# Sparse attention block followed by a SwiGLU feed-forward layer, float32

A Trainium2 kernel in raw Bass, and a series of changes to it. Each change is traced through the code, then its result is given.

The kernel runs an attention block and then a SwiGLU feed-forward layer over 512 rows. Most matmul operands are split into a high part that ACT copies and a low part that DVE subtracts, and PE adds three products of the parts in PSUM. In the feed-forward part a slab has 16 gate and up units "g" and 14 down units "d": slab 0 runs UPS, slabs 1 to 10 run MIXED (1 to 8 in a loop of four pairs), and slab 11 runs DOWNS. Feed-forward weights arrive on SP's queue, units pass through the four-deep rings `wh` and `wl`, and the down products use seven-product sums of weight blocks, which DVE adds from PSUM into `x2`. Counting semaphores such as `lo_ready`, `units_used`, `m_hi`, `m_lo`, `m_sums` and `y_added` order the engines, and `Own` orders DVE behind its own results through `vector_done`.

## The kernel

This version passes the check below. Parts that the changes do not touch are left out, as marked.

~~~python
import concourse.bass as bass
from concourse import mybir
from contextlib import ExitStack
P = 128
S, D = 512, 2048
HEADS, GROUPS, DH = 16, 4, 128
REP = HEADS // GROUPS
CMP_LEN, CMP_STRIDE = 32, 16
N_CMP = (S - CMP_LEN) // CMP_STRIDE + 1
CPAD = 32
SEL_BLOCK, N_SELECT, WINDOW = 64, 16, 512
D_FF = 5632
EPS = 1e-6
MASKED = -2.0 ** 100
FLOOR = -2.0 ** 66
TT = S // P
KD = D // P
QCOL = 0
KVCOL = [HEADS * DH + n * GROUPS * DH for n in range(6)]
GATECOL = HEADS * DH + 6 * GROUPS * DH
NG = 3 * HEADS
UNIT = 1024
RAW, RING = 2, 4
CMP_UNITS = 13
# ... lines 25 to 27 left out
F0 = B0 + 8
SLABS = D_FF // 512
G_UNITS, QUAD, DOWN = 16, 7, 14
TURN = G_UNITS + DOWN
UPS = [("g", j) for j in range(G_UNITS)]
MIXED = [("g", 0), ("g", 1), ("d", 0), ("d", 1)] \
    + [e for r in range(6) for e in (("g", 2 + r), ("d", 2 + 2 * r), ("d", 3 + 2 * r))] + UPS[8:]
DOWNS = [("d", j) for j in range(DOWN)]
PAIRS = (SLABS - 3) // 2
T3_DONE, T1_DONE, T2_DONE, T4_DONE = 1, 2, 3, 4
S1, S2, S3, N4, M0A, M1A, M1B = range(7)
LEFT = [M0A, M1A, S2, S1, S3, N4, M1B]
LAST = GROUPS - 1
OWN = LAST * REP
STEPS = REP * 2 * TT
HEAD_FILL = [0, 1, 2, 3]
FILL_P = [[4, 5, 6], [7], [], [8], [9], [], [10], [11], [12], [13], [14], [15], [], [], [16], [17],
          [18], [19], [20], [21], [22, 23], [], [24], [25], [26], [], [27], [28], [], [], [29], [30]]
TAIL_P = [31]
FILL_A = [[4, 5], []] + [[h + 6 * c for h in half] for c in range(6) for half in ([6, 7], [8, 9], [10, 11], [])] \
    + [[42], [43], [], [], [44], [45]]
TAIL_A, END_A = [46], 47
V_AT, K_AT, Q_AT = (next(i for i, f in enumerate(FILL_P) if u in f) for u in (7, 15, 23))
# ... lines 51 to 54 left out
def nsa_swiglu_block(nc, x, mix_g, ffn_g, w_in, b_gate, q_g, k_g, cmp_pos, cmp_w1, cmp_b1, cmp_w2,
                     w_out, w_gate, w_up, w_down, out):
    f32, f32r, bf16 = mybir.dt.float32, mybir.dt.float32r, mybir.dt.bfloat16
    ACT, ALU, AX = mybir.ActivationFunctionType, mybir.AluOpType, mybir.AxisListType
    NC4 = N_CMP * GROUPS
    ctx = ExitStack()
    with ctx:
        def sb(name, shape, dt=f32):
            return ctx.enter_context(nc.sbuf_tensor(name, shape, dt))
        def over(name, shape, at, dt=f32):
            return nc.alloc_sbuf_tensor_at(name, shape, dt, offset=at)
        def sem(name):
            return ctx.enter_context(nc.semaphore(name))
# ... lines 68 to 77 left out
        CB = [P, CMP_STRIDE, S // CMP_STRIDE + 2, GROUPS]
# ... lines 79 to 89 left out
        PT_AT = [0, 3, 6, 4]
# ... lines 91 to 121 left out
        ps = ctx.enter_context(nc.psum_tensor("ps", [P, 8, S], f32))
        def bank(b):
            return ps[:, b, :]
# ... lines 125 to 128 left out
        raw_loaded = [sem(f"raw_loaded{i}") for i in range(RAW)]
        hi_ready, lo_ready, units_used = sem("hi_ready"), sem("lo_ready"), sem("units_used")
        zeroed, consts_ready, ident16_ready = sem("zeroed"), sem("consts_ready"), sem("ident16_ready")
        vector_done = sem("vector_done")
# ... lines 133 to 146 left out
        trc_done, ptc_hi, ptc_ready = sem("trc_done"), sem("ptc_hi"), sem("ptc_ready")
        s_done, nb_ready, exp_done, p_ready = sem("s_done"), sem("nb_ready"), sem("exp_done"), sem("p_ready")
        tr_done, pt_hi, pt_lo, pv_done, o_ready = (sem(n) for n in ("tr_done", "pt_hi", "pt_lo", "pv_done", "o_ready"))
        ot_hi, ot_lo, own_hi, own_lo = sem("ot_hi"), sem("ot_lo"), sem("own_hi"), sem("own_lo")
        x2a_added, x2b_added, x2_sq = sem("x2a_added"), sem("x2b_added"), sem("x2_sq")
        h2_ready, h2T_banks, h2T_hi, h2T_lo = sem("h2_ready"), sem("h2T_banks"), sem("h2T_hi"), sem("h2T_lo")
        r2_den, r2_root, r2_diag, rb_done = sem("r2_den"), sem("r2_root"), sem("r2_diag"), sem("rb_done")
        gs_ready, silu_done, m_ready, m_hi, m_lo = (sem(n) for n in ("gs_ready", "silu_done", "m_ready", "m_hi", "m_lo"))
        down_loaded = [sem(f"down_loaded{i}") for i in range(4)]
        sums_ready, m_sums = sem("sums_ready"), sem("m_sums")
        y_added, stored = sem("y_added"), sem("stored")
        w_in_v = w_in[0].rearrange("(q k p) c -> q p k c", k=4, p=P)
        w_in_8 = w_in[0].rearrange("(q k p) c -> q p k c", k=8, p=P)
        w_gate_v = w_gate[0].rearrange("(q k p) c -> q p k c", k=4, p=P)
        w_up_v = w_up[0].rearrange("(q k p) c -> q p k c", k=4, p=P)
        w1_v = cmp_w1[0].rearrange("t (j l p) c -> t j p l c", l=8, p=P)
        w_out_v = w_out[0].rearrange("(q k p) c -> q p k c", k=4, p=P)
        w_down_v = w_down[0].rearrange("(s b c p) n -> c p s b n", b=2, c=2, p=P)
        def wait(eng, s, base, per=0, i=0):
            eng.wait_ge(s, i * per + base if per else base)
        def ended(halves):
            return [w // 2 for w in halves if w % 2]
        class Own:
            def __init__(self, eng):
                self.eng, self.base, self.local, self.per, self.i = eng, 0, 0, 0, 0
            def done(self, ins):
                ins.then_inc(vector_done, 1)
                self.local += 1
            def settle(self):
                wait(self.eng, vector_done, self.base + self.local, self.per, self.i)
            def enter(self, i, per):
                self.base += self.local
                self.local, self.per, self.i = 0, per, i
            def leave(self, turns):
                assert self.local == self.per, (self.local, self.per)
                self.base += turns * self.per
                self.local, self.per, self.i = 0, 0, 0
        H_BANKS = [0, 1, 2, 3, 4, 5, 6, 7, 2, 3, 4, 5, 6, 7, 2, 3]
        def proj_bank(p, part):
            return 2 if isinstance(p, int) and p == 0 and part % 2 == 0 else 6
        def pt_tiles(i, pt):
            t, bk = i % TT, bank(4 + i % 2)
            if t < TT - 1:
                return [(pt[:, t:t + 3 * t + 1:3, :], bk[:, 0:(t + 1) * P].rearrange("p (k c) -> p k c", c=P))]
            return [(pt[:, t:t + 7:3, :], bk[:, 0:t * P].rearrange("p (k c) -> p k c", c=P)),
                    (pt[:, PT_AT[t] + t, :], bk[:, t * P:(t + 1) * P])]
        def down_bank(j):
            return 4 + 2 * ((j // QUAD + j % QUAD) % 2)
        def operands_at(order, j):
            if order is DOWNS or order is UPS or j == G_UNITS - 1:
                return ("g", j)
            return ("d", DOWN - 1)
        block = ctx.enter_context(nc.Block())
        @block.sync
        def _(sp):
            def unit(n, halves, per=0, i=0):
                if n >= RAW:
                    wait(sp, lo_ready, n - RAW + 1, per, i)
                for dst, src in halves:
                    sp.dma_start(dst, src).then_inc(raw_loaded[n % RAW], 16)
            def k_halves(n, src, k):
                dst = raw[:, n % RAW, :].rearrange("p (k c) -> p k c", k=k)
                return [(dst[:, a:a + k // 2, :], src[:, a:a + k // 2, :]) for a in (0, k // 2)]
            def column_halves(n, src_a, src_b):
                dst = raw[:, n % RAW, :].rearrange("p (k c) -> p k c", k=4)
                return [(dst[:, :, 0:P], src_a), (dst[:, :, P:2 * P], src_b)]
# ... lines 213 to 223 left out
            for t in range(TT):
                sp.dma_start(x_rows[:, t, :], x[0, t * P:(t + 1) * P, :]).then_inc(x_loaded[t], 16)
                if t == 0:
                    sp.dma_start(gain_row[:, :], mix_g.to_broadcast([P, D])).then_inc(gain_loaded, 16)
            for ty in range(2):
                n = ty * CMP_UNITS
# ... lines 230 to 237 left out
            group_units(P0, 0, 0, 0)
            with sp.Fori(0, LAST) as g:
                group_units(P0 + P_UNITS, P_UNITS, g, g + 1)
            for c in range(8):
                for q in range(3):
                    n = A0 + 3 * c + q
                    unit(n, k_halves(n, w_out_v[q][:, :, c * 256:(c + 1) * 256], 4))
            for c in range(8):
                unit(B0 + c, k_halves(B0 + c, w_out_v[3][:, :, c * 256:(c + 1) * 256], 4))
            def up_unit(n, s, i, j):
                b, q, w = j // 8, j % 8 // 2, (w_gate_v, w_up_v)[j % 2]
                src = w[q][:, :, bass.ds(i * 1024 + s * 512 + b * 256, 256)]
                for dst, half in k_halves(n, src, 4):
                    sp.dma_start(dst, half).then_inc(raw_loaded[n % RAW], 16)
            def down_block(r, s, i, quad):
                c, col = r // 2, quad * 1024 + r % 2 * 512
                for b in range(2):
                    src = w_down_v[c][:, bass.ds(i * 2 + s, 1), b, col:col + 512].rearrange("p s n -> p (s n)")
                    sp.dma_start(down[:, r, b * 512:(b + 1) * 512], src).then_inc(down_loaded[r], 16)
            def ffn_loads(order, n0, s, i):
                for p, (kind, j) in enumerate(order):
                    if kind == "g":
                        if s < SLABS - 1 or j + RAW < G_UNITS:
                            wait(sp, lo_ready, n0 + p + 1, 2 * TURN, i)
                            up_unit(F0 + j, s + (j + RAW) // G_UNITS, i, (j + RAW) % G_UNITS)
                        if ("d", 0) not in order and j == 12:
                            sp.wait_ge(rb_done, 1)
                            for r in (0, 2, 1, 3):
                                down_block(r, 0, 0, 0)
                        continue
                    quad, o = j // QUAD, j % QUAD
                    if o in (2, 3, 5, 6) and (s < SLABS or quad == 0):
                        wait(sp, lo_ready, n0 + p + 1, 2 * TURN, i)
                        down_block({2: 0, 3: 1, 5: 3, 6: 2}[o], s - 1 + quad, i, 1 - quad)
            for j in range(RAW):
                sp.wait_ge(lo_ready, F0 + j - RAW + 1)
                up_unit(F0 + j, 0, 0, j)
            ffn_loads(UPS, F0, 0, 0)
            with sp.Fori(0, PAIRS) as i:
                for h in range(2):
                    ffn_loads(MIXED, F0 + G_UNITS + h * TURN, 1 + h, i)
            for s in (SLABS - 2, SLABS - 1):
                ffn_loads(MIXED, F0 + G_UNITS + (s - 1) * TURN, s, 0)
            ffn_loads(DOWNS, F0 + G_UNITS + (SLABS - 1) * TURN, SLABS, 0)
            out_v = out[0].rearrange("(t p) d -> p t d", p=P)
            for quad in range(2):
                for done, row, half in ((2, 0, 0), (5, 2, 1), (6, 0, 1), (7, 2, 0)):
                    at = (slice(None), slice(row, row + 2), slice(quad * 1024 + half * 512, quad * 1024 + half * 512 + 512))
                    sp.wait_ge(y_added, (SLABS - 1) * DOWN + quad * QUAD + done)
                    sp.dma_start(out_v[at], x2[at]).then_inc(stored, 16)
            sp.wait_ge(stored, 128)
        @block.gpsimd
        def _(pool):
            pool.dma_start(rows[0:64, :], cmp_pos[0].rearrange("t l d -> (t l) d")).then_inc(rows_loaded, 16)
            pool.dma_start(rows[64:66, :], cmp_b1[0]).then_inc(rows_loaded, 16)
            pool.dma_start(rows[66:67, :], q_g).then_inc(rows_loaded, 16)
            pool.dma_start(rows[67:70, :], k_g[0]).then_inc(rows_loaded, 16)
            pool.memset(ident[:, :], 0.0).then_inc(zeroed, 1)
            pool.memset(causal[:, :], 0.0).then_inc(zeroed, 1)
            pool.memset(causal_cmp[:, :, :], 0.0).then_inc(zeroed, 1)
            pool.memset(inv128[:, :], 1.0 / P).then_inc(zeroed, 1)
            pool.memset(neg_half[:, :], -0.5).then_inc(zeroed, 1)
            pool.memset(kch[:, :, :].bitcast(f32), 0.0).then_inc(zeroed, 1)
            pool.memset(kcl[:, :, :].bitcast(f32), 0.0).then_inc(zeroed, 1)
            pool.memset(hdn3[:, :, :, N_CMP:], 0.0).then_inc(zeroed, 1)
            pool.wait_ge(zeroed, 8)
            pool.affine_select(out=ident[:, :], in_=ident[:, :], compare_op=ALU.not_equal, fill=1.0, base=0,
                               pattern=[[-1, P]], channel_multiplier=1).then_inc(consts_ready, 1)
            pool.affine_select(out=causal[:, :], in_=causal[:, :], compare_op=ALU.is_ge, fill=MASKED, base=0,
                               pattern=[[-1, P]], channel_multiplier=1).then_inc(consts_ready, 1)
            pool.affine_select(out=causal_cmp[:, :, :], in_=causal_cmp[:, :, :], compare_op=ALU.is_ge,
                               fill=MASKED, base=-(CMP_LEN - 1), pattern=[[P, TT], [-CMP_STRIDE, CPAD]],
                               channel_multiplier=1).then_inc(consts_ready, 1)
            pool.dma_start(bgate[:, :], b_gate.to_broadcast([P, NG])).then_inc(bgate_loaded, 16)
            pool.dma_start(w2[:, :, :], cmp_w2[0].rearrange("t p d -> p t d")).then_inc(w2_loaded, 16)
            def inverse_root(ap, done):
                n, m = ap.shape
                pool.tensor_tensor(ap, ap, neg_half[0:n, 0:1].to_broadcast([n, m]), ALU.pow).then_inc(done, 1)
            for t in range(TT):
                pool.wait_ge(rms_den, t + 1)
                inverse_root(rr[:, t:t + 1], rms_root)
            pool.wait_ge(kc_den, 1)
            inverse_root(krr[0:NC4, 0:1], kc_root)
            def group_roots(p):
                wait(pool, k_den, 1, 1, p)
                inverse_root(krr[:, :], k_root)
                for b in range(2):
                    wait(pool, q_den, b + 1, 2, p)
                    inverse_root(rqn[:, b * 2 * TT:(b + 1) * 2 * TT], rqn_ready)
            group_roots(0)
            with pool.Fori(0, LAST) as g:
                group_roots(g + 1)
            for t in range(TT):
                if t < OWN // TT:
                    pool.wait_ge(ot_lo, 2 * t + 2)
                pool.dma_start(x2[:, t, :], x[0, t * P:(t + 1) * P, :]).then_inc(x2_loaded, 16)
            pool.dma_start(gain_row[:, :], ffn_g.to_broadcast([P, D])).then_inc(gain2_loaded, 16)
            pool.wait_ge(r2_den, 1)
            inverse_root(rr[:, :], r2_root)
        @block.scalar
        def _(act):
            def copy(dst, src):
                return nc.scalar.activation(dst, src, ACT.Copy)
            def square(dst, src):
                return nc.scalar.activation(dst, src, ACT.Square)
            def split(n, per=0, i=0):
                wait(act, raw_loaded[n % RAW], 32 * (n // RAW + 1), 32 * per // RAW, i)
                if n >= RING:
                    wait(act, units_used, n - RING + 1, per, i)
                copy(wh[:, n % RING, :], raw[:, n % RAW, :]).then_inc(hi_ready, 1)
            def sum_squares(t):
                act.wait_ge(x_loaded[t], 16)
                if t >= 2:
                    act.wait_ge(ss_done, t - 1)
                nc.scalar.activation(x_sq[:, t % 2, :], x_rows[:, t, :], ACT.Square,
                                     accum_out=ss[:, t:t + 1]).then_inc(ss_done, 1)
            def hidden_columns(t):
                for q in range(4):
                    act.wait_ge(hT_banks, 4 * t + q + 1)
                    copy(hTh[:, 4 * q:4 * q + 4, t * P:(t + 1) * P],
                         bank(H_BANKS[4 * t + q]).rearrange("p (k c) -> p k c", k=4)).then_inc(hT_hi, 1)
# ... lines 359 to 400 left out
            def values_out(per, i, p):
                wait(act, units_used, P0 + 4, per, i)
                for b in range(2):
                    copy(vst[:, b, :], bank(proj_bank(p, 0) + b)).then_inc(vst_ready, 1)
            def keys_out(per, i, p):
                wait(act, units_used, P0 + 8, per, i)
                for b in range(2):
                    square(sq[:, b, :], bank(proj_bank(p, 1) + b)).then_inc(ksq_ready, 1)
# ... lines 409 to 418 left out
            def keys_split(p):
                wait(act, k_norm, 2, 2, p)
                copy(kh[:, :, :], kst[:, :, :]).then_inc(k_hi, 1)
            def values_split(p):
                wait(act, vst_ready, 2, 2, p)
                copy(vh[:, :, :].rearrange("p t c -> p (t c)"), vst[:, :, :].rearrange("p a s -> p (a s)"))\
                    .then_inc(v_hi, 1)
# ... lines 426 to 444 left out
            def attention(g, fill, tail, last):
                def compressed_exp():
                    wait(act, cs_ready, 1, 1, g)
                    nc.scalar.activation(pc[:, :, :], pc[:, :, :], ACT.Exp).then_inc(c_exp, 1)
# ... lines 449 to 469 left out
                def first_out(q):
                    copy(hTh[:, 2 * q:2 * q + 2, :], ot[:, 2 * q:2 * q + 2, :]).then_inc(ot_hi, 1)
                def after(j):
                    ends = () if last else (V_AT, K_AT, Q_AT)
                    return ([] if j in ends else ended(fill[j])) + (ended(fill[j - 1]) if j - 1 in ends else [])
                def splits(units):
                    for u in units:
                        if last:
                            split(A0 + u + RING)
                        else:
                            split(P0 + P_UNITS + u + RING, P_UNITS, g)
# ... lines 481 to 514 left out
                head_out(REP - 1)
                splits(ended(tail + [END_A] if last else tail))
                if not last:
                    values_split(g + 1)
            with act.Fori(0, LAST) as g:
                attention(g, FILL_P, TAIL_P, False)
            attention(LAST, FILL_A, TAIL_A, True)
            def hidden_part(c):
                for kk in range(4):
                    act.wait_ge(h2T_banks, 4 * c + kk + 1)
                    copy(hTh[:, 4 * c + kk, :], bank(kk + 4 * (c == 3))).then_inc(h2T_hi, 1)
            for c in range(4):
# ... lines 527 to 530 left out
                for t in range(TT):
                    act.wait_ge(x2b_added, 4 * c + 4)
                    if c or t:
                        act.wait_ge(x2_sq, 4 * c + t)
                    nc.scalar.activation(pbuf[:, 0, :], x2[:, t, c * 512:(c + 1) * 512], ACT.Square,
                                         accum_out=ss[:, 4 * c + t:4 * c + t + 1]).then_inc(x2_sq, 1)
            def up_split(n, s, i, j):
                r = F0 + s * G_UNITS + j
                wait(act, raw_loaded[r % RAW], 32 * (r // RAW + 1), 64 * G_UNITS // RAW, i)
                wait(act, units_used, n - RING + 1, 2 * TURN, i)
                copy(wh[:, n % RING, :], raw[:, r % RAW, :]).then_inc(hi_ready, 1)
            def down_split(n, s, i, j):
                turn, o = 2 * (s - 1) + j // QUAD, j % QUAD
                if o in (0, 1, 5):
                    r = (0, 2, 0, 0, 0, 3)[o]
                    wait(act, down_loaded[r], 32 * (turn + 1), 128, i)
                    src = down[:, r, :]
                else:
                    src, done = {2: (down[:, 0, :], T2_DONE), 3: (down[:, 1, :], T1_DONE), 4: (t3[:, :], T3_DONE),
                                 6: (down[:, 2, :], T4_DONE)}[o]
                    wait(act, sums_ready, 4 * turn + done, 16, i)
                wait(act, units_used, n - RING + 1, 2 * TURN, i)
                copy(wh[:, n % RING, :], src).then_inc(hi_ready, 1)
            def slab(order, after, n0, s, i):
                ahead = [(s, e) for e in order] + [(s + 1, e) for e in after]
                for p, (kind, j) in enumerate(order):
                    if s == 0 and j == 1:
                        hidden_part(3)
                    if kind == "g" and j in (6, 14):
                        wait(act, gs_ready, 2 * s + j // 8 + 1, 4, i)
                        nc.scalar.activation(ffn_work[:, 0:2, :], ffn_work[:, 0:2, :], ACT.Silu).then_inc(silu_done, 1)
                    for b in range(2):
                        if (kind, j) == operands_at(order, 8 * b + 7):
                            wait(act, m_ready, 2 * s + b + 1, 4, i)
                            wait(act, units_used, n0 + p + 1, 2 * TURN, i)
                            copy(opsh[:, b, M0A, :], ffn_work[:, 2, 0:256]).then_inc(m_hi, 1)
                            copy(opsh[:, b, M1A:M1B + 1, :].rearrange("p o c -> p (o c)"), ffn_work[:, 3, :]).then_inc(m_hi, 1)
                            wait(act, m_sums, 2 * s + b + 1, 4, i)
                            copy(opsh[:, b, S1:N4 + 1, :].rearrange("p o c -> p (o c)"),
                                 ffn_work[:, 0:2, :].rearrange("p a c -> p (a c)")).then_inc(m_hi, 1)
                    if p + RING < len(ahead):
                        turn, (what, unit) = ahead[p + RING]
                        (up_split if what == "g" else down_split)(n0 + p + RING, turn, i, unit)
            slab(UPS, MIXED[:RING], F0, 0, 0)
            with act.Fori(0, PAIRS) as i:
                for h in range(2):
                    slab(MIXED, MIXED[:RING], F0 + G_UNITS + h * TURN, 1 + h, i)
            slab(MIXED, MIXED[:RING], F0 + G_UNITS + (SLABS - 3) * TURN, SLABS - 2, 0)
            slab(MIXED, DOWNS[:RING], F0 + G_UNITS + (SLABS - 2) * TURN, SLABS - 1, 0)
            slab(DOWNS, [], F0 + G_UNITS + (SLABS - 1) * TURN, SLABS, 0)
        @block.vector
        def _(dve):
            own = Own(dve)
            def lo(dst, src, hi, done):
                nc.vector.tensor_tensor(dst, src, hi.bitcast(f32), ALU.subtract).then_inc(done, 1)
            def split(n, per=0, i=0):
                wait(dve, hi_ready, n + 1, per, i)
                lo(wl[:, n % RING, :], raw[:, n % RAW, :], wh[:, n % RING, :], lo_ready)
            dve.wait_ge(consts_ready, 1)
            nc.vector.tensor_copy(ident16[:, :], ident[:, :]).then_inc(ident16_ready, 1)
# ... lines 591 to 599 left out
            def hidden_columns(t):
                for q in range(4):
                    dve.wait_ge(hT_hi, 4 * t + q + 1)
                    at = (slice(None), slice(4 * q, 4 * q + 4), slice(t * P, (t + 1) * P))
                    lo(hTl[at], bank(H_BANKS[4 * t + q]).rearrange("p (k c) -> p k c", k=4), hTh[at], hT_lo)
# ... lines 605 to 616 left out
            for ty in range(2):
                for j in range(CMP_UNITS):
# ... lines 619 to 660 left out
                    if j == CMP_UNITS - 1:
# ... lines 662 to 665 left out
                        nc.vector.tensor_tensor(hb[:, ty:ty + 1], bank(4)[:, S // 4:S // 4 + 1], hb[:, ty:ty + 1],
                                                ALU.add).then_inc(hb_ready, 1)
            def keys_out(p):
                for b in range(2):
                    wait(dve, ksq_ready, b + 1, 2, p)
                    nc.vector.tensor_scalar(kst[:, b, :], bank(proj_bank(p, 1) + b), gains[:, 1 + b:2 + b], None, ALU.mult)\
                        .then_inc(kst_ready, 1)
            def keys_den(p):
                wait(dve, ksum_done, 1, 1, p)
                nc.vector.tensor_scalar(krr[:, :], bank(0)[:, 0:8], EPS, P ** -2.0, ALU.add, ALU.mult)\
                    .then_inc(k_den, 1)
            def keys_diag(p):
                wait(dve, k_root, 1, 1, p)
                for j in range(8):
                    last = nc.vector.tensor_scalar(diag[:, j, :], ident[:, :], krr[:, j:j + 1], None, ALU.mult)
                last.then_inc(kdiag_ready, 1)
            def keys_norm(p, b):
                wait(dve, kst_ready, 2, 2, p)
                wait(dve, kb_done, b + 1, 2, p)
                nc.vector.tensor_tensor(kst[:, b, :], kst[:, b, :], bank(0), ALU.mult).then_inc(k_norm, 1)
            def queries_out(p, h0):
                for h in (h0, h0 + 1):
                    wait(dve, qsq_ready, h + 1, 4, p)
                    lo(ql[:, h, :], bank(proj_bank(p, 2 + h0 // 2) + h - h0), qh[:, h, :], q_lo)
            def queries_den(p, h0):
                wait(dve, qsum_done, h0 // 2 + 1, 2, p)
                at = slice(h0 * TT, (h0 + 2) * TT)
                nc.vector.tensor_scalar(rqn[:, at], bank(0)[:, at], EPS, float(DH), ALU.add, ALU.mult)\
                    .then_inc(q_den, 1)
            def keys_split(p):
                wait(dve, k_hi, 1, 1, p)
                lo(kl[:, :, :], kst[:, :, :], kh[:, :, :], k_lo)
            def values_split(p):
                wait(dve, v_hi, 1, 1, p)
                lo(vl[:, :, :].rearrange("p t c -> p (t c)"), vst[:, :, :].rearrange("p a s -> p (a s)"),
                   vh[:, :, :].rearrange("p t c -> p (t c)"), v_lo)
            for u in range(P_UNITS):
# ... lines 703 to 722 left out
                if u == 2:
                    dve.wait_ge(gates_done, 1)
                    dve.wait_ge(bgate_loaded, 16)
                    nc.vector.tensor_tensor(gates[:, :, :], bank(4).rearrange("p (t c) -> p t c", t=TT)[:, :, P - NG:P],
                                            bgate[:, :].rearrange("p (a c) -> p a c", a=1).to_broadcast([P, TT, NG]),
                                            ALU.add).then_inc(gate_arg, 1)
                if u == 3:
                    dve.wait_ge(gate_exp, 1)
# ... lines 731 to 738 left out
            def attention(g, fill, tail, last):
# ... lines 740 to 748 left out
                def first_out(q):
                    dve.wait_ge(ot_hi, q + 1)
                    lo(hTl[:, 2 * q:2 * q + 2, :], ot[:, 2 * q:2 * q + 2, :], hTh[:, 2 * q:2 * q + 2, :], ot_lo)
                def after(j):
                    ends = () if last else (V_AT, K_AT, Q_AT)
                    return ([] if j in ends else ended(fill[j])) + (ended(fill[j - 1]) if j - 1 in ends else [])
                def splits(units):
                    for u in units:
                        if last and u % 3 == 2:
# ... lines 758 to 760 left out
                            for b in range(2):
                                at = x2[:, 2 * b:2 * b + 2, u // 3 * 256:(u // 3 + 1) * 256]
                                nc.vector.tensor_tensor(at, at, bank(6 + b).rearrange("p (t c) -> p t c", t=2),
                                                        ALU.add).then_inc(x2a_added, 1)
                        if last:
                            split(A0 + u + RING)
# ... lines 767 to 774 left out
                def each(ap):
                    return ap.rearrange("p (i a) -> p i a", a=1).to_broadcast([P, REP * TT, CPAD])
# ... lines 777 to 833 left out
                def pt_part(i):
                    wait(dve, pt_hi, i + 1, STEPS, g)
                    for (dst, src), (hi, _) in zip(pt_tiles(i, ptl), pt_tiles(i, pth)):
                        last_ = nc.vector.tensor_tensor(dst, src, hi.bitcast(f32), ALU.subtract)
                    last_.then_inc(pt_lo, 1)
# ... lines 839 to 895 left out
            def hidden_part(c):
                for kk in range(4):
                    dve.wait_ge(h2T_hi, 4 * c + kk + 1)
                    lo(hTl[:, 4 * c + kk, :], bank(kk + 4 * (c == 3)), hTh[:, 4 * c + kk, :], h2T_lo)
            for c in range(4):
                for half in range(2):
                    u = 2 * c + half
                    dve.wait_ge(units_used, B0 + u + 1)
                    for b in range(2):
                        at = x2[:, 2 * b:2 * b + 2, u * 256:(u + 1) * 256]
                        nc.vector.tensor_tensor(at, at, bank(4 + 2 * half + b).rearrange("p (t c) -> p t c", t=2),
                                                ALU.add).then_inc(x2b_added, 1)
                    if half == 0:
                        split(B0 + u + RING)
# ... lines 910 to 921 left out
            own.done(nc.vector.reduce_sum(rr[:, :], ss[:, :].rearrange("p (c t) -> p t c", t=TT), axis=AX.X))
            own.settle()
            own.done(nc.vector.tensor_scalar(rr[:, :], rr[:, :], 1.0 / D, EPS, ALU.mult, ALU.add))
            own.settle()
            nc.vector.tensor_scalar(rr[:, :], rr[:, :], P ** -2.0, None, ALU.mult).then_inc(r2_den, 1)
            dve.wait_ge(r2_root, 1)
            for t in range(TT):
                last = nc.vector.tensor_scalar(diag[:, t, :], ident[:, :], rr[:, t:t + 1], None, ALU.mult)
            last.then_inc(r2_diag, 1)
            def up_split(n, s, i, j):
                wait(dve, hi_ready, n + 1, 2 * TURN, i)
                lo(wl[:, n % RING, :], raw[:, (F0 + s * G_UNITS + j) % RAW, :], wh[:, n % RING, :], lo_ready)
            def add(out_, a, b):
                nc.vector.tensor_tensor(out_, a, b, ALU.add).then_inc(sums_ready, 1)
            def down_split(n, s, i, j):
                turn, o = 2 * (s - 1) + j // QUAD, j % QUAD
                if o == 2:
                    wait(dve, sums_ready, 4 * turn + T1_DONE, 16, i)
                    add(down[:, 0, :], down[:, 1, :], down[:, 3, :])
                    wait(dve, sums_ready, 4 * turn + T2_DONE, 16, i)
                    add(down[:, 2, :], down[:, 0, :], down[:, 2, :])
                src = (down[:, 0, :], down[:, 2, :], down[:, 0, :], down[:, 1, :], t3[:, :], down[:, 3, :], down[:, 2, :])[o]
                wait(dve, hi_ready, n + 1, 2 * TURN, i)
                lo(wl[:, n % RING, :], src, wh[:, n % RING, :], lo_ready)
                if o == 1:
                    wait(dve, down_loaded[1], 32 * (turn + 1), 128, i)
                    wait(dve, down_loaded[3], 32 * (turn + 1), 128, i)
                    add(t3[:, :], down[:, 1, :], down[:, 3, :])
                    add(down[:, 1, :], down[:, 0, :], down[:, 1, :])
            def down_out(n, s, i, j):
                quad, o = j // QUAD, j % QUAD
                before = 14 * (s - 1) + QUAD * quad
                row, half, op, after = ((0, 0, ALU.add, 0), (0, 0, ALU.add, 1), (0, 1, ALU.subtract, 0), (2, 1, ALU.add, 0),
                                        (2, 1, ALU.subtract, 4), (0, 1, ALU.add, 3), (2, 0, ALU.add, 0))[o]
                at = x2[:, row:row + 2, quad * 1024 + half * 512:quad * 1024 + half * 512 + 512]
                wait(dve, units_used, n + 1, 2 * TURN, i)
                if after:
                    wait(dve, y_added, before + after, 2 * DOWN, i)
                nc.vector.tensor_tensor(at, at, ps[:, down_bank(j):down_bank(j) + 2, :], op).then_inc(y_added, 1)
            def slab(order, after, n0, s, i):
                ahead = [(s, e) for e in order] + [(s + 1, e) for e in after]
                both = rbc[:, :].rearrange("p (a c) -> p a c", a=1).to_broadcast([P, 2, S])
                for p, (kind, j) in enumerate(order):
                    n, b = n0 + p, j // 8
                    if s == 0 and j == 1:
                        hidden_part(3)
                    if s == 0 and j == 4:
                        dve.wait_ge(rb_done, 1)
                        own.done(nc.vector.tensor_copy(rbc[:, :], bank(4)))
                        own.settle()
                    if kind == "g" and j in (6, 14):
                        wait(dve, units_used, n + 1, 2 * TURN, i)
                        nc.vector.tensor_tensor(ffn_work[:, 0:2, :], ps[:, 4 * b:4 * b + 2, :], both, ALU.mult)\
                            .then_inc(gs_ready, 1)
                    if kind == "g" and j in (7, 15):
                        wait(dve, units_used, n + 1, 2 * TURN, i)
                        own.done(nc.vector.tensor_tensor(ffn_work[:, 2:4, :], ps[:, 4 * b + 2:4 * b + 4, :], both, ALU.mult))
                        own.settle()
                        wait(dve, silu_done, 2 * s + b + 1, 4, i)
                        nc.vector.tensor_tensor(ffn_work[:, 2:4, :], ffn_work[:, 0:2, :], ffn_work[:, 2:4, :], ALU.mult)\
                            .then_inc(m_ready, 1)
                        wait(dve, m_ready, 2 * s + b + 1, 4, i)
                        m0a, m0b, m1a, m1b = (ffn_work[:, 2 + c, a:a + 256] for c in range(2) for a in (0, 256))
                        s1, s2, s3, n4 = (ffn_work[:, c, a:a + 256] for c in range(2) for a in (0, 256))
                        own.done(nc.vector.tensor_tensor(s1, m0b, m1b, ALU.subtract))
                        nc.vector.tensor_tensor(s3, m0a, m0b, ALU.subtract)
                        own.settle()
                        own.done(nc.vector.tensor_tensor(s2, s1, m0a, ALU.subtract))
                        own.settle()
                        nc.vector.tensor_tensor(n4, m1a, s2, ALU.add).then_inc(m_sums, 1)
                    for b in range(2):
                        if (kind, j) == operands_at(order, 8 * b + 7):
                            wait(dve, m_hi, 6 * s + 3 * b + 1, 12, i)
                            lo(opsl[:, b, M0A, :], ffn_work[:, 2, 0:256], opsh[:, b, M0A, :], m_lo)
                            wait(dve, m_hi, 6 * s + 3 * b + 2, 12, i)
                            lo(opsl[:, b, M1A:M1B + 1, :].rearrange("p o c -> p (o c)"), ffn_work[:, 3, :],
                               opsh[:, b, M1A:M1B + 1, :].rearrange("p o c -> p (o c)"), m_lo)
                            wait(dve, m_hi, 6 * s + 3 * b + 3, 12, i)
                            lo(opsl[:, b, S1:N4 + 1, :].rearrange("p o c -> p (o c)"),
                               ffn_work[:, 0:2, :].rearrange("p a c -> p (a c)"),
                               opsh[:, b, S1:N4 + 1, :].rearrange("p o c -> p (o c)"), m_lo)
                    if kind == "d":
                        down_out(n, s, i, j)
                    if p + RING < len(ahead):
                        turn, (what, unit) = ahead[p + RING]
                        (up_split if what == "g" else down_split)(n + RING, turn, i, unit)
            slab(UPS, MIXED[:RING], F0, 0, 0)
            with dve.Fori(0, PAIRS) as i:
                own.enter(i, 12)
                for h in range(2):
                    slab(MIXED, MIXED[:RING], F0 + G_UNITS + h * TURN, 1 + h, i)
                own.leave(PAIRS)
            slab(MIXED, MIXED[:RING], F0 + G_UNITS + (SLABS - 3) * TURN, SLABS - 2, 0)
            slab(MIXED, DOWNS[:RING], F0 + G_UNITS + (SLABS - 2) * TURN, SLABS - 1, 0)
            slab(DOWNS, [], F0 + G_UNITS + (SLABS - 1) * TURN, SLABS, 0)
        @block.tensor
        def _(pe):
            def mm(out_, a, b, start=False, stop=False):
                return nc.tensor.matmul(out_, a, b, start=start, stop=stop, skip_group_check=True)
            def mm3(out_, a, b, start, stop):
                mm(out_, a[0], b[0], start=start)
                mm(out_, a[0], b[1])
                return mm(out_, a[1], b[0], stop=stop)
            def arrive(n, per=0, i=0):
                wait(pe, lo_ready, n + 1, per, i)
            def columns_half(n, q, half, bk):
                for kk in range(4):
                    k, at = 4 * q + kk, slice(kk * 256 + half * P, kk * 256 + half * P + P)
                    last = mm3(bank(bk), (wh[:, n % RING, at], wl[:, n % RING, at]), (hTh[:, k, :], hTl[:, k, :]),
                               k == 0, k == KD - 1)
                if half:
                    last.then_inc(units_used, 1)
# ... lines 1034 to 1147 left out
            def keys_sums(p):
                wait(pe, ksq_ready, 2, 2, p)
                for j in range(8):
                    last = mm(bank(0)[:, j:j + 1], sq[:, j // TT, j % TT * P:(j % TT + 1) * P], inv128[:, 0:1], True, True)
                last.then_inc(ksum_done, 1)
# ... lines 1153 to 1335 left out
            def norm_bcast():
                pe.wait_ge(r2_diag, 1)
                pe.wait_ge(h2T_lo, 13)
                for t in range(TT):
                    last = mm(bank(4)[:, t * P:(t + 1) * P], inv128[:, :], diag[:, t, :], True, True)
                last.then_inc(rb_done, 1)
            def hidden_unit(n, j):
                for half in range(2):
                    columns_half(n, j % 8 // 2, half, j // 8 * 4 + j % 2 * 2 + half)
            def product(n, j):
                o, b = LEFT[j % QUAD], down_bank(j)
                for tt in range(2):
                    for kk in range(2):
                        ts, at = slice(tt * P, (tt + 1) * P), slice(kk * 512, (kk + 1) * 512)
                        last = mm3(bank(b + tt), (opsh[:, kk, o, ts], opsl[:, kk, o, ts]),
                                   (wh[:, n % RING, at], wl[:, n % RING, at]), kk == 0 and j % QUAD in (0, 1, 3), kk == 1)
                last.then_inc(units_used, 1)
            def slab(order, n0, s, i):
                for p, (kind, j) in enumerate(order):
                    n = n0 + p
                    wait(pe, lo_ready, n + 1, 2 * TURN, i)
                    if kind == "d":
                        if j == 0:
                            wait(pe, m_lo, 6 * s, 12, i)
                        if j >= 2:
                            wait(pe, y_added, DOWN * (s - 1) + j - 1, 2 * DOWN, i)
                        product(n, j)
                        continue
                    if s == 0 and j == 0:
                        pe.wait_ge(h2T_lo, 12)
                    if s == 0 and j == 1:
                        hidden_tiles(3)
                    if s == 0 and j == 4:
                        norm_bcast()
                    if s == 0 and j == 6:
                        pe.wait_ge(h2T_lo, 16)
                    if s == 0 and j == 8:
                        pe.wait_ge(gs_ready, 1)
                    if s and j == 0:
                        wait(pe, m_ready, 2 * (s - 1) + 1, 4, i)
                    if s and j == 8:
                        wait(pe, y_added, DOWN * s, 2 * DOWN, i)
                    hidden_unit(n, j)
            slab(UPS, F0, 0, 0)
            with pe.Fori(0, PAIRS) as i:
                for h in range(2):
                    slab(MIXED, F0 + G_UNITS + h * TURN, 1 + h, i)
            for s in (SLABS - 2, SLABS - 1):
                slab(MIXED, F0 + G_UNITS + (s - 1) * TURN, s, 0)
            slab(DOWNS, F0 + G_UNITS + (SLABS - 1) * TURN, SLABS, 0)
DVE_GROUP = 4 + 5 + 4 + 3 * STEPS
_INS = ['x', 'norm_mix_g', 'norm_ffn_g', 'nsa_w_in', 'nsa_b_gate', 'nsa_q_norm_g', 'nsa_k_norm_g', 'nsa_cmp_pos',
        'nsa_cmp_w1', 'nsa_cmp_b1', 'nsa_cmp_w2', 'nsa_w_out', 'ffn_w_gate', 'ffn_w_up', 'ffn_w_down']
_OUTS = [((1, 512, 2048), 'float32')]
def kernel(**inputs):
    import numpy as _np
    import concourse.bacc as _bacc
    from concourse import mybir as _mybir
    from concourse.bass_utils import run_bass_kernel_spmd as _run
    nc = _bacc.Bacc("TRN2", target_bir_lowering=False, num_devices=1)
    arrays, args = {}, []
    for name in _INS:
        a = _np.ascontiguousarray(inputs[name])
        arrays[f"in_{name}_dram"] = a
        args.append(nc.dram_tensor(f"in_{name}_dram", a.shape, _mybir.dt.from_np(a.dtype), kind="ExternalInput").ap())
    for i, (shape, dtype) in enumerate(_OUTS):
        dt = _mybir.dt.from_np(_np.dtype(dtype))
        args.append(nc.dram_tensor(f"out_{i}_dram", shape, dt, kind="ExternalOutput").ap())
# ... lines 1404 to 1408 left out
~~~

## The check

Each version is built for the chip and then run in the instruction-level simulator with its race detector on. The run must end, and the outputs must be finite and agree with the reference within bounds. A version can fail by a data race (a PSUM bank conflict among them), a semaphore race, a deadlock, NaN or inf, wrong values, a read of memory that it has not written, or a refusal by the build. The simulator fills memory that was never written with NaN and refuses most reads of bytes that still belong to an earlier tile.

## Change 1, to the kernel above

~~~diff
--- before.py
+++ after.py
@@ -963,6 +963,8 @@
                 both = rbc[:, :].rearrange("p (a c) -> p a c", a=1).to_broadcast([P, 2, S])
                 for p, (kind, j) in enumerate(order):
                     n, b = n0 + p, j // 8
+                    if kind == "d":
+                        down_out(n, s, i, j)
                     if s == 0 and j == 1:
                         hidden_part(3)
                     if s == 0 and j == 4:
@@ -985,17 +987,19 @@
                         s1, s2, s3, n4 = (ffn_work[:, c, a:a + 256] for c in range(2) for a in (0, 256))
                         own.done(nc.vector.tensor_tensor(s1, m0b, m1b, ALU.subtract))
                         nc.vector.tensor_tensor(s3, m0a, m0b, ALU.subtract)
-                        own.settle()
-                        own.done(nc.vector.tensor_tensor(s2, s1, m0a, ALU.subtract))
-                        own.settle()
-                        nc.vector.tensor_tensor(n4, m1a, s2, ALU.add).then_inc(m_sums, 1)
                     for b in range(2):
                         if (kind, j) == operands_at(order, 8 * b + 7):
+                            m0a, m1a = ffn_work[:, 2, 0:256], ffn_work[:, 3, 0:256]
+                            s1, s2, n4 = ffn_work[:, 0, 0:256], ffn_work[:, 0, 256:512], ffn_work[:, 1, 256:512]
                             wait(dve, m_hi, 6 * s + 3 * b + 1, 12, i)
-                            lo(opsl[:, b, M0A, :], ffn_work[:, 2, 0:256], opsh[:, b, M0A, :], m_lo)
+                            lo(opsl[:, b, M0A, :], m0a, opsh[:, b, M0A, :], m_lo)
+                            own.settle()
+                            own.done(nc.vector.tensor_tensor(s2, s1, m0a, ALU.subtract))
                             wait(dve, m_hi, 6 * s + 3 * b + 2, 12, i)
                             lo(opsl[:, b, M1A:M1B + 1, :].rearrange("p o c -> p (o c)"), ffn_work[:, 3, :],
                                opsh[:, b, M1A:M1B + 1, :].rearrange("p o c -> p (o c)"), m_lo)
+                            own.settle()
+                            nc.vector.tensor_tensor(n4, m1a, s2, ALU.add).then_inc(m_sums, 1)
                             wait(dve, m_hi, 6 * s + 3 * b + 3, 12, i)
                             lo(opsl[:, b, S1:N4 + 1, :].rearrange("p o c -> p (o c)"),
                                ffn_work[:, 0:2, :].rearrange("p a c -> p (a c)"),
@@ -1355,8 +1359,8 @@
                     n = n0 + p
                     wait(pe, lo_ready, n + 1, 2 * TURN, i)
                     if kind == "d":
-                        if j == 0:
-                            wait(pe, m_lo, 6 * s, 12, i)
+                        if j < 3:
+                            wait(pe, m_lo, 6 * s - 2 + j, 12, i)
                         if j >= 2:
                             wait(pe, y_added, DOWN * (s - 1) + j - 1, 2 * DOWN, i)
                         product(n, j)
~~~

The change inserts a `down_out` call at the top of the DVE's `slab` loop, moves the `s2` and `n4` computations among the operand splits, and staggers the PE's `m_lo` wait. Two things are to be checked: whether each product enters `x2` exactly once with `y_added` rising `DOWN` per slab, and whether each `m_lo` threshold covers the `opsh` and `opsl` slices that `product` reads.

For a "d" unit the loop now calls `down_out` at its top and again after the splits. The first such unit is `("d", 0)` of slab 1, where nothing is issued between the calls, since `operands_at(MIXED, 7)` is `("d", 13)`. Both calls read and write `x2[:, 0:2, 0:512]` and add banks 4 and 5. The table gives `after` 0 here, so neither waits on `y_added`, and the second call's only wait, `units_used`, was met before the first. Its read of `x2` has no semaphore behind the first call's write: a read-after-write race.

Even if ordered, product 0 would enter `x2` twice and `y_added` would rise 28 per slab, not 14. PE's threshold 2 for product 3 in slab 1 would be met before product 1's banks 6 and 7 are read. That unit comes later than the race.

The `m_lo` waits hold. Increments `6 * s - 2`, `6 * s - 1` and `6 * s` are half 1's M0A, M1A–M1B and S1–N4 splits, each behind ACT's `m_hi`, and products 0, 1 and 2 read M0A, M1A and S2.

Verdict: it fails with a data race.

Result: the version failed with a data race.

~~~text
RaceCondition: Single-core race (core 0)
READ(x_rows) without proper synchronization with prior op WRITE(x_rows) which is DVE instruction #1283, but this READ is only synchronized with DVE instructions through #1280.
Prior Instruction I-4927 : DVE TensorTensor wait:S[units_used]>=R[DVE_tmp_4924] out=[dt.float32@x_rows_set:[[8192, 128], [2048, 2], [1, 512]]] in=[dt.float32@x_rows_set:[[8192, 128], [2048, 2], [1, 512]], dt.float32@ps_set+2048:[[4096, 128], [1, 1024]]] op=AluOpType.add  update:S[y_added]++1
Current Instruction I-4929 : DVE TensorTensor wait:S[units_used]>=R[DVE_tmp_4924] out=[dt.float32@x_rows_set:[[8192, 128], [2048, 2], [1, 512]]] in=[dt.float32@x_rows_set:[[8192, 128], [2048, 2], [1, 512]], dt.float32@ps_set+2048:[[4096, 128], [1, 1024]]] op=AluOpType.add  update:S[y_added]++1
~~~

## Change 2, to the kernel above

~~~diff
--- before.py
+++ after.py
@@ -963,6 +963,8 @@
                 both = rbc[:, :].rearrange("p (a c) -> p a c", a=1).to_broadcast([P, 2, S])
                 for p, (kind, j) in enumerate(order):
                     n, b = n0 + p, j // 8
+                    if kind == "d":
+                        down_out(n, s, i, j)
                     if s == 0 and j == 1:
                         hidden_part(3)
                     if s == 0 and j == 4:
@@ -985,23 +987,23 @@
                         s1, s2, s3, n4 = (ffn_work[:, c, a:a + 256] for c in range(2) for a in (0, 256))
                         own.done(nc.vector.tensor_tensor(s1, m0b, m1b, ALU.subtract))
                         nc.vector.tensor_tensor(s3, m0a, m0b, ALU.subtract)
-                        own.settle()
-                        own.done(nc.vector.tensor_tensor(s2, s1, m0a, ALU.subtract))
-                        own.settle()
-                        nc.vector.tensor_tensor(n4, m1a, s2, ALU.add).then_inc(m_sums, 1)
                     for b in range(2):
                         if (kind, j) == operands_at(order, 8 * b + 7):
+                            m0a, m1a = ffn_work[:, 2, 0:256], ffn_work[:, 3, 0:256]
+                            s1, s2, n4 = ffn_work[:, 0, 0:256], ffn_work[:, 0, 256:512], ffn_work[:, 1, 256:512]
                             wait(dve, m_hi, 6 * s + 3 * b + 1, 12, i)
-                            lo(opsl[:, b, M0A, :], ffn_work[:, 2, 0:256], opsh[:, b, M0A, :], m_lo)
+                            lo(opsl[:, b, M0A, :], m0a, opsh[:, b, M0A, :], m_lo)
+                            own.settle()
+                            own.done(nc.vector.tensor_tensor(s2, s1, m0a, ALU.subtract))
                             wait(dve, m_hi, 6 * s + 3 * b + 2, 12, i)
                             lo(opsl[:, b, M1A:M1B + 1, :].rearrange("p o c -> p (o c)"), ffn_work[:, 3, :],
                                opsh[:, b, M1A:M1B + 1, :].rearrange("p o c -> p (o c)"), m_lo)
+                            own.settle()
+                            nc.vector.tensor_tensor(n4, m1a, s2, ALU.add).then_inc(m_sums, 1)
                             wait(dve, m_hi, 6 * s + 3 * b + 3, 12, i)
                             lo(opsl[:, b, S1:N4 + 1, :].rearrange("p o c -> p (o c)"),
                                ffn_work[:, 0:2, :].rearrange("p a c -> p (a c)"),
                                opsh[:, b, S1:N4 + 1, :].rearrange("p o c -> p (o c)"), m_lo)
-                    if kind == "d":
-                        down_out(n, s, i, j)
                     if p + RING < len(ahead):
                         turn, (what, unit) = ahead[p + RING]
                         (up_split if what == "g" else down_split)(n + RING, turn, i, unit)
~~~

The change moves `down_out` to the top of the DVE's `slab` loop and moves the `s2` and `n4` computations from the multiply step to between the operand splits. Two things are to be checked: whether the `m_hi` and `m_sums` waits between ACT and DVE form no cycle, and whether `s1` and `s2` stay intact and complete until their readers run, including where the splits wait for unit `("d", 13)`.

ACT's first two copies of a half wait for `m_ready` and `units_used`; its third waits for `m_sums` at `2 * s + b + 1`. DVE's `s2` follows the first `m_hi`, `n4` follows the second, and only the last split waits for the third. Two copies lead to `n4`, `n4` to the third copy, that copy to the last split, and nothing points back. At `("d", 13)` both engines also wait for product 13, for which PE wants `y_added` at `DOWN * (s - 1) + 12`: the adds of products 0 to 11, made in earlier steps. No circle closes.

`s1` carries an `own.done`; the `own.settle()` before `s2` waits for it, and the one before `n4` waits for `s2`. In MIXED the multiply is at place 19 and the splits at place 21. Between them DVE writes only `x2` and `wl`. `ffn_work[:, 0:2, :]` is next written at `("g", 14)`, place 28, behind a PE unit whose `wl` split was issued at place 24, and `ffn_work[:, 2:4, :]` at place 29. `own` keeps 3 counts per half, 12 per iteration.

Verdict: it passes the check.

Result: the version passed the check.

## Change 3, on top of change 2

~~~diff
--- before.py
+++ after.py
@@ -34,9 +34,10 @@
     + [e for r in range(6) for e in (("g", 2 + r), ("d", 2 + 2 * r), ("d", 3 + 2 * r))] + UPS[8:]
 DOWNS = [("d", j) for j in range(DOWN)]
 PAIRS = (SLABS - 3) // 2
-T3_DONE, T1_DONE, T2_DONE, T4_DONE = 1, 2, 3, 4
+T2_DONE, T4_DONE = 1, 2
 S1, S2, S3, N4, M0A, M1A, M1B = range(7)
 LEFT = [M0A, M1A, S2, S1, S3, N4, M1B]
+W12_COPY = 4
 LAST = GROUPS - 1
 OWN = LAST * REP
 STEPS = REP * 2 * TT
@@ -153,6 +154,7 @@
         r2_den, r2_root, r2_diag, rb_done = sem("r2_den"), sem("r2_root"), sem("r2_diag"), sem("rb_done")
         gs_ready, silu_done, m_ready, m_hi, m_lo = (sem(n) for n in ("gs_ready", "silu_done", "m_ready", "m_hi", "m_lo"))
         down_loaded = [sem(f"down_loaded{i}") for i in range(4)]
+        t3_loaded, t3_summed, t1_summed = sem("t3_loaded"), sem("t3_summed"), sem("t1_summed")
         sums_ready, m_sums = sem("sums_ready"), sem("m_sums")
         y_added, stored = sem("y_added"), sem("stored")
         w_in_v = w_in[0].rearrange("(q k p) c -> q p k c", k=4, p=P)
@@ -250,10 +252,12 @@
                 for dst, half in k_halves(n, src, 4):
                     sp.dma_start(dst, half).then_inc(raw_loaded[n % RAW], 16)
             def down_block(r, s, i, quad):
+                dst, done = (t3[:, :], t3_loaded) if r == W12_COPY else (down[:, r, :], down_loaded[r])
+                r = 1 if r == W12_COPY else r
                 c, col = r // 2, quad * 1024 + r % 2 * 512
                 for b in range(2):
                     src = w_down_v[c][:, bass.ds(i * 2 + s, 1), b, col:col + 512].rearrange("p s n -> p (s n)")
-                    sp.dma_start(down[:, r, b * 512:(b + 1) * 512], src).then_inc(down_loaded[r], 16)
+                    sp.dma_start(dst[:, b * 512:(b + 1) * 512], src).then_inc(done, 16)
             def ffn_loads(order, n0, s, i):
                 for p, (kind, j) in enumerate(order):
                     if kind == "g":
@@ -262,13 +266,13 @@
                             up_unit(F0 + j, s + (j + RAW) // G_UNITS, i, (j + RAW) % G_UNITS)
                         if ("d", 0) not in order and j == 12:
                             sp.wait_ge(rb_done, 1)
-                            for r in (0, 2, 1, 3):
+                            for r in (0, 1, 3, W12_COPY, 2):
                                 down_block(r, 0, 0, 0)
                         continue
                     quad, o = j // QUAD, j % QUAD
-                    if o in (2, 3, 5, 6) and (s < SLABS or quad == 0):
+                    if o >= 2 and (s < SLABS or quad == 0):
                         wait(sp, lo_ready, n0 + p + 1, 2 * TURN, i)
-                        down_block({2: 0, 3: 1, 5: 3, 6: 2}[o], s - 1 + quad, i, 1 - quad)
+                        down_block({2: 0, 3: 1, 4: W12_COPY, 5: 3, 6: 2}[o], s - 1 + quad, i, 1 - quad)
             for j in range(RAW):
                 sp.wait_ge(lo_ready, F0 + j - RAW + 1)
                 up_unit(F0 + j, 0, 0, j)
@@ -334,6 +338,13 @@
             pool.dma_start(gain_row[:, :], ffn_g.to_broadcast([P, D])).then_inc(gain2_loaded, 16)
             pool.wait_ge(r2_den, 1)
             inverse_root(rr[:, :], r2_root)
+            for turn in range(2 * SLABS):
+                pool.wait_ge(down_loaded[0], 32 * (turn + 1))
+                pool.wait_ge(down_loaded[1], 32 * (turn + 1))
+                pool.dma_start(down[:, 1, :], down[:, 0, :], accum_op=ALU.add).then_inc(t1_summed, 16)
+                pool.wait_ge(down_loaded[3], 32 * (turn + 1))
+                pool.wait_ge(t3_loaded, 32 * (turn + 1))
+                pool.dma_start(t3[:, :], down[:, 3, :], accum_op=ALU.add).then_inc(t3_summed, 16)
         @block.scalar
         def _(act):
             def copy(dst, src):
@@ -545,10 +556,12 @@
                     r = (0, 2, 0, 0, 0, 3)[o]
                     wait(act, down_loaded[r], 32 * (turn + 1), 128, i)
                     src = down[:, r, :]
+                elif o in (3, 4):
+                    src, done = ((down[:, 1, :], t1_summed), (t3[:, :], t3_summed))[o - 3]
+                    wait(act, done, 16 * (turn + 1), 64, i)
                 else:
-                    src, done = {2: (down[:, 0, :], T2_DONE), 3: (down[:, 1, :], T1_DONE), 4: (t3[:, :], T3_DONE),
-                                 6: (down[:, 2, :], T4_DONE)}[o]
-                    wait(act, sums_ready, 4 * turn + done, 16, i)
+                    src, done = (down[:, 0, :], T2_DONE) if o == 2 else (down[:, 2, :], T4_DONE)
+                    wait(act, sums_ready, 2 * turn + done, 8, i)
                 wait(act, units_used, n - RING + 1, 2 * TURN, i)
                 copy(wh[:, n % RING, :], src).then_inc(hi_ready, 1)
             def slab(order, after, n0, s, i):
@@ -936,18 +949,14 @@
             def down_split(n, s, i, j):
                 turn, o = 2 * (s - 1) + j // QUAD, j % QUAD
                 if o == 2:
-                    wait(dve, sums_ready, 4 * turn + T1_DONE, 16, i)
+                    wait(dve, lo_ready, n, 2 * TURN, i)
+                    wait(dve, t1_summed, 16 * (turn + 1), 64, i)
                     add(down[:, 0, :], down[:, 1, :], down[:, 3, :])
-                    wait(dve, sums_ready, 4 * turn + T2_DONE, 16, i)
+                    wait(dve, sums_ready, 2 * turn + T2_DONE, 8, i)
                     add(down[:, 2, :], down[:, 0, :], down[:, 2, :])
                 src = (down[:, 0, :], down[:, 2, :], down[:, 0, :], down[:, 1, :], t3[:, :], down[:, 3, :], down[:, 2, :])[o]
                 wait(dve, hi_ready, n + 1, 2 * TURN, i)
                 lo(wl[:, n % RING, :], src, wh[:, n % RING, :], lo_ready)
-                if o == 1:
-                    wait(dve, down_loaded[1], 32 * (turn + 1), 128, i)
-                    wait(dve, down_loaded[3], 32 * (turn + 1), 128, i)
-                    add(t3[:, :], down[:, 1, :], down[:, 3, :])
-                    add(down[:, 1, :], down[:, 0, :], down[:, 1, :])
             def down_out(n, s, i, j):
                 quad, o = j // QUAD, j % QUAD
                 before = 14 * (s - 1) + QUAD * quad
~~~

The change moves the T1 and T3 block sums from DVE adds to accumulating Pool DMAs, with a second load of one block into `t3` and renumbered semaphores. Two things are to be checked: whether `down[:, 3, :]` has landed before the first add in DVE's `down_split` reads it, and whether every reload of `down` or `t3` follows the last read of the old contents, Pool's DMAs included.

The first add of DVE's `down_split` runs at `o == 2` behind `t1_summed`, which Pool raises after blocks 0 and 1 alone. Earlier, at `o` 1, ACT's copy waits for `down_loaded[2]` at `32 * (turn + 1)`, and DVE's `lo` waits for that copy's `hi_ready`. SP issues block 2 after block 3 both in `(0, 1, 3, W12_COPY, 2)` and in the reload map, at `o` 6 and 5. Each load spans 128 partitions, hence 16 engines, and the Trainium skill's page "DMA: Bandwidth & Descriptors" says a completion increment lands only after every earlier write of its engine. Block 3 has landed.

Each reload waits for its own unit's `lo`. Block 0 goes at `o` 2, after both adds on DVE's strict FIFO queue and after Pool's first DMA, awaited through `t1_summed`. Block 1 goes at 3, after T1's `lo`. `t3` goes at 4, where ACT awaited `t3_summed`; that DMA also reads block 3, reloaded at 5. Block 2 goes at 6, after T4's `lo`. Loads number 1 + 20 + 1 = 22, Pool's `2 * SLABS` turns.

Verdict: it passes the check.

Result: the version passed the check.

## Change 4, on top of change 3

~~~diff
--- before.py
+++ after.py
@@ -1366,8 +1366,8 @@
                     n = n0 + p
                     wait(pe, lo_ready, n + 1, 2 * TURN, i)
                     if kind == "d":
-                        if j == 0:
-                            wait(pe, m_lo, 6 * s, 12, i)
+                        if j < 3:
+                            wait(pe, m_lo, 6 * s - 2 + j, 12, i)
                         if j >= 2:
                             wait(pe, y_added, DOWN * (s - 1) + j - 1, 2 * DOWN, i)
                         product(n, j)
@@ -1384,8 +1384,8 @@
                         pe.wait_ge(gs_ready, 1)
                     if s and j == 0:
                         wait(pe, m_ready, 2 * (s - 1) + 1, 4, i)
-                    if s and j == 8:
-                        wait(pe, y_added, DOWN * s, 2 * DOWN, i)
+                    if s and j in (8, 9):
+                        wait(pe, y_added, DOWN * s + j - 9, 2 * DOWN, i)
                     hidden_unit(n, j)
             slab(UPS, F0, 0, 0)
             with pe.Fori(0, PAIRS) as i:
~~~

The change splits the PE's `m_lo` wait across the first three products and its `y_added` wait across hidden units 8 and 9. Two things are to be checked: whether each `m_lo` threshold covers the `opsh` and `opsl` slices its `product` reads, and whether `y_added` at `DOWN * s - 1` means DVE has finished reading the two banks that hidden unit 8 overwrites.

The splits of slab `s - 1` raise `m_lo` six times: half 0's M0A, M1A–M1B and S1–N4 give `6 * s - 5` to `6 * s - 3`, half 1's give `6 * s - 2` to `6 * s`. Each follows the `m_hi` of ACT's copy into the same `opsh` slice. `product` reads one operand for `kk` 0 and 1. By `LEFT`, product 0 reads M0A and waits for `6 * s - 2`, product 1 reads M1A and waits for `6 * s - 1`, product 2 reads S2 and waits for `6 * s`, which covers the rest. The M0A split of half 1 also follows, through `m_hi` and `m_ready`, the multiplies that read banks 4 to 7.

`down_out` runs once per "d" unit, in order, so the 13th increment of slab `s`, `DOWN * s - 1`, is product 12's add. `down_bank(12)` is 4, and hidden unit 8 writes banks 4 and 5. Hidden unit 9 writes banks 6 and 7, last filled by product 13, since `down_bank(13)` is 6; its threshold `DOWN * s` is that product's add. Each pair of banks is read before it is overwritten.

Verdict: it passes the check.

Result: the version passed the check.

## Change 5, on top of change 3

~~~diff
--- before.py
+++ after.py
@@ -338,13 +338,15 @@
             pool.dma_start(gain_row[:, :], ffn_g.to_broadcast([P, D])).then_inc(gain2_loaded, 16)
             pool.wait_ge(r2_den, 1)
             inverse_root(rr[:, :], r2_root)
-            for turn in range(2 * SLABS):
-                pool.wait_ge(down_loaded[0], 32 * (turn + 1))
-                pool.wait_ge(down_loaded[1], 32 * (turn + 1))
+            def block_sums(i):
+                wait(pool, down_loaded[0], 32, 32, i)
+                wait(pool, down_loaded[1], 32, 32, i)
                 pool.dma_start(down[:, 1, :], down[:, 0, :], accum_op=ALU.add).then_inc(t1_summed, 16)
-                pool.wait_ge(down_loaded[3], 32 * (turn + 1))
-                pool.wait_ge(t3_loaded, 32 * (turn + 1))
+                wait(pool, down_loaded[3], 32, 32, i)
+                wait(pool, t3_loaded, 32, 32, i)
                 pool.dma_start(t3[:, :], down[:, 3, :], accum_op=ALU.add).then_inc(t3_summed, 16)
+            with pool.Fori(0, 2 * SLABS) as i:
+                block_sums(i)
         @block.scalar
         def _(act):
             def copy(dst, src):
@@ -1366,8 +1368,8 @@
                     n = n0 + p
                     wait(pe, lo_ready, n + 1, 2 * TURN, i)
                     if kind == "d":
-                        if j == 0:
-                            wait(pe, m_lo, 6 * s, 12, i)
+                        if j < 3:
+                            wait(pe, m_lo, 6 * s - 2 + j, 12, i)
                         if j >= 2:
                             wait(pe, y_added, DOWN * (s - 1) + j - 1, 2 * DOWN, i)
                         product(n, j)
~~~

The change turns Pool's unrolled block-sum loop into a `pool.Fori` with per-iteration thresholds, and staggers the PE's `m_lo` wait over the first three products. Two things are to be checked: whether the thresholds in `block_sums` equal the unrolled ones for every one of the `2 * SLABS` turns, and whether each `m_lo` threshold covers the `opsh` and `opsl` slices that `product` reads.

`wait` asks for `i * per + base`, so `wait(pool, down_loaded[0], 32, 32, i)` asks for 32 * i + 32, the unrolled `32 * (turn + 1)` with `i` in place of `turn`. Block 1, block 3 and `t3_loaded` have the same form. `pool.Fori(0, 2 * SLABS)` runs `i` from 0 to 21, and its last threshold is 704. SP loads each block once in slab 0, twice in each of slabs 1 to 10 and once in slab 11: 22 loads of two increments of 16, also 704. Each turn still adds 16 to `t1_summed` and to `t3_summed`, so the readers' `16 * (turn + 1)` stand.

For the operands, slab `s - 1` raises `m_lo` by one per split: half 1's M0A, M1A–M1B and S1–N4 are increments `6 * s - 2`, `6 * s - 1` and `6 * s`, after half 0's three. Products 0, 1 and 2 read M0A, M1A and S2 of both halves and wait for exactly these; later products run behind `6 * s`. Each `lo` waited for ACT's `m_hi`, so the `opsh` slice is written as well. The M0A split behind `6 * s - 2` also follows, through `m_hi` and `m_ready`, the multiplies that last read banks 4 to 7, which products 0 and 1 overwrite.

Verdict: it passes the check.

Result: the version passed the check.

## Change 6, on top of change 2

~~~diff
--- before.py
+++ after.py
@@ -1357,8 +1357,8 @@
                     n = n0 + p
                     wait(pe, lo_ready, n + 1, 2 * TURN, i)
                     if kind == "d":
-                        if j == 0:
-                            wait(pe, m_lo, 6 * s, 12, i)
+                        if j < 3:
+                            wait(pe, m_lo, 6 * s - 2 + j, 12, i)
                         if j >= 2:
                             wait(pe, y_added, DOWN * (s - 1) + j - 1, 2 * DOWN, i)
                         product(n, j)
~~~

The change replaces the PE's single `m_lo` wait before the first product by rising waits before the first three. Two things are to be checked: whether `6 * s - 2 + j` covers the `opsh` and `opsl` slices named by `LEFT` for each product, and whether `m_lo` at `6 * s - 2` implies that DVE has finished reading the banks that the first products overwrite.

In slab `s - 1` DVE raises `m_lo` at six splits: M0A, M1A–M1B and S1–N4 of half 0, then of half 1, the last three being `6 * s - 2`, `6 * s - 1` and `6 * s`. Each `lo` first waits for the `m_hi` of ACT's copy, so a count covers `opsh` and `opsl` alike. `product` reads `kk` 0 and 1 of one operand: by `LEFT`, product 0 takes M0A, product 1 M1A, product 2 S2. Their thresholds are the half 1 splits of those very slices, and products 3 to 13 follow the wait for `6 * s`.

Product 0 writes banks 4 and 5, product 1 banks 6 and 7. Their last readers in slab `s - 1` are the multiplies at `("g", 14)`, on `ps[:, 4:6]`, and `("g", 15)`, on `ps[:, 6:8]`. The first raises `gs_ready`, which ACT's Silu awaits; the second is settled by `own.settle()`. The next multiply needs both and raises `m_ready` to `2 * s`; ACT's M0A copy waits for that and makes `m_hi` `6 * s - 2`, which the M0A split awaits. Both reads are finished at `6 * s - 2`.

Verdict: it passes the check.

Result: the version passed the check.

## Change 7, on top of change 3

~~~diff
--- before.py
+++ after.py
@@ -996,19 +996,17 @@
                         s1, s2, s3, n4 = (ffn_work[:, c, a:a + 256] for c in range(2) for a in (0, 256))
                         own.done(nc.vector.tensor_tensor(s1, m0b, m1b, ALU.subtract))
                         nc.vector.tensor_tensor(s3, m0a, m0b, ALU.subtract)
+                        own.settle()
+                        own.done(nc.vector.tensor_tensor(s2, s1, m0a, ALU.subtract))
+                        own.settle()
+                        nc.vector.tensor_tensor(n4, m1a, s2, ALU.add).then_inc(m_sums, 1)
                     for b in range(2):
                         if (kind, j) == operands_at(order, 8 * b + 7):
-                            m0a, m1a = ffn_work[:, 2, 0:256], ffn_work[:, 3, 0:256]
-                            s1, s2, n4 = ffn_work[:, 0, 0:256], ffn_work[:, 0, 256:512], ffn_work[:, 1, 256:512]
                             wait(dve, m_hi, 6 * s + 3 * b + 1, 12, i)
-                            lo(opsl[:, b, M0A, :], m0a, opsh[:, b, M0A, :], m_lo)
-                            own.settle()
-                            own.done(nc.vector.tensor_tensor(s2, s1, m0a, ALU.subtract))
+                            lo(opsl[:, b, M0A, :], ffn_work[:, 2, 0:256], opsh[:, b, M0A, :], m_lo)
                             wait(dve, m_hi, 6 * s + 3 * b + 2, 12, i)
                             lo(opsl[:, b, M1A:M1B + 1, :].rearrange("p o c -> p (o c)"), ffn_work[:, 3, :],
                                opsh[:, b, M1A:M1B + 1, :].rearrange("p o c -> p (o c)"), m_lo)
-                            own.settle()
-                            nc.vector.tensor_tensor(n4, m1a, s2, ALU.add).then_inc(m_sums, 1)
                             wait(dve, m_hi, 6 * s + 3 * b + 3, 12, i)
                             lo(opsl[:, b, S1:N4 + 1, :].rearrange("p o c -> p (o c)"),
                                ffn_work[:, 0:2, :].rearrange("p a c -> p (a c)"),
@@ -1366,8 +1364,8 @@
                     n = n0 + p
                     wait(pe, lo_ready, n + 1, 2 * TURN, i)
                     if kind == "d":
-                        if j == 0:
-                            wait(pe, m_lo, 6 * s, 12, i)
+                        if j < 3:
+                            wait(pe, m_lo, 6 * s - 2 + j, 12, i)
                         if j >= 2:
                             wait(pe, y_added, DOWN * (s - 1) + j - 1, 2 * DOWN, i)
                         product(n, j)
~~~

The change returns the `s2` and `n4` computations to the multiply step, ahead of the operand splits, and staggers the PE's `m_lo` wait over the first three products. Two things are to be checked: whether each `m_lo` threshold covers the `opsh` and `opsl` slices its `product` reads, and whether `own.settle()` orders `s1`, `s2` and `n4` with the `own` count still 12 per iteration.

DVE's three splits per half raise `m_lo` in the order M0A, M1A–M1B, S1–N4, so in slab `s - 1` half 1 supplies `6 * s - 2`, `6 * s - 1` and `6 * s` after half 0's three. `product` reads both halves of one operand. `LEFT` gives M0A, M1A and S2 for products 0, 1 and 2, and `6 * s - 2 + j` names the half 1 split of each; the remaining operands are inside `6 * s`. The `lo` behind each count waited for `m_hi`, so ACT's `opsh` copy is in place too. The M0A split of half 1 also follows, through `m_hi` and `m_ready`, the multiplies that last read banks 4 to 7, which products 0 and 1 overwrite.

At the multiply step `s1` has an `own.done`, and the `own.settle()` after `s3` waits for it before `s2` reads it. `s2` has the next `own.done`, settled before `n4` reads it. `n4` raises `m_sums` once per half, matching ACT's `2 * s + b + 1`. In MIXED half 0's sums wait from place 19 to the splits at place 21; `ffn_work[:, 0:2, :]` is next written at place 28. The counts are the up multiply, `s1` and `s2`: 3 per half, 6 per slab, 12 per pair, as `own.leave` asserts.

Verdict: it passes the check.

Result: the version passed the check.

## Change 8, on top of change 3

~~~diff
--- before.py
+++ after.py
@@ -949,7 +949,6 @@
             def down_split(n, s, i, j):
                 turn, o = 2 * (s - 1) + j // QUAD, j % QUAD
                 if o == 2:
-                    wait(dve, lo_ready, n, 2 * TURN, i)
                     wait(dve, t1_summed, 16 * (turn + 1), 64, i)
                     add(down[:, 0, :], down[:, 1, :], down[:, 3, :])
                     wait(dve, sums_ready, 2 * turn + T2_DONE, 8, i)
@@ -1366,8 +1365,8 @@
                     n = n0 + p
                     wait(pe, lo_ready, n + 1, 2 * TURN, i)
                     if kind == "d":
-                        if j == 0:
-                            wait(pe, m_lo, 6 * s, 12, i)
+                        if j < 3:
+                            wait(pe, m_lo, 6 * s - 2 + j, 12, i)
                         if j >= 2:
                             wait(pe, y_added, DOWN * (s - 1) + j - 1, 2 * DOWN, i)
                         product(n, j)
~~~

The change removes the `lo_ready` wait before the sums in the DVE's `down_split` and staggers the PE's `m_lo` wait over the first three products. Two things are to be checked: whether the earlier `lo` reads of `down[:, 0, :]` and `down[:, 2, :]` are ordered before the adds that overwrite them, and whether each `m_lo` threshold covers the `opsh` and `opsl` slices that `product` reads.

In MIXED `("d", 7)` stands at place 12, so DVE splits it in the step of `("d", 4)`, place 8: its `lo` reads `down[:, 0, :]` and raises `lo_ready`. `("d", 9)`, `o == 2`, is split at place 11, and its first add writes `down[:, 0, :]`. The latest progress DVE has waited for is `units_used` of `("d", 6)`, place 11. PE ran that unit on `lo_ready` of place 11 and `y_added` `DOWN * (s - 1) + 5`, which reaches the add of `("d", 4)`, issued just before the `lo`. `t1_summed` follows the loads of blocks 0 and 1. In slab 1 nothing shows that read complete: a write-after-read race on block 0.

For MIXED's `("d", 2)` the `own.settle()` at `("g", 15)` lies between read and write. Block 2's add waits for `sums_ready` of an add issued after its `lo`. Four Vector instructions on a strict FIFO queue separate the racing pair, but the check demands a semaphore.

The `m_lo` waits hold: `6 * s - 2`, `6 * s - 1`, `6 * s` are half 1's splits of M0A, M1A and S2.

Verdict: it fails with a data race.

Result: the version failed with a data race.

~~~text
RaceCondition: Single-core race (core 0)
WRITE(down_56) without proper synchronization with prior op READ(down_56) which is DVE instruction #1292, but this WRITE is only synchronized with DVE instructions through #1291.
Prior Instruction I-5134 : DVE TensorTensor wait:S[hi_ready]>=R[DVE_tmp_5131] out=[dt.float32r@wl_set+2048:[[4096, 128], [1, 1024]]] in=[dt.float32@down_56_set:[[4096, 128], [1, 1024]], dt.float32@wh_set+2048:[[4096, 128], [1, 1024]]] op=AluOpType.subtract  update:S[lo_ready]++1
Current Instruction I-5153 : DVE TensorTensor wait:S[t1_summed]>=R[DVE_tmp_5150] out=[dt.float32@down_56_set:[[4096, 128], [1, 1024]]] in=[dt.float32@down_56_set+1024:[[4096, 128], [1, 1024]], dt.float32@down_56_set+3072:[[4096, 128], [1, 1024]]] op=AluOpType.add  update:S[sums_ready]++1
~~~
